# A change to a kernel

A Trainium2 kernel in raw Bass. Each change is traced through the code before it is run; then its result is given, and at the end why.

## The inputs

From the reference program:

~~~python
D_MODEL = 1024
BATCH = 1
SEQ = 256
DEPTH = 1
CHUNK = 64
LEFT_CHUNKS = 8
BAND = (LEFT_CHUNKS + 1) * CHUNK
N_HEADS = 8
HEAD_DIM = 64
ATTN_W = N_HEADS * HEAD_DIM
CONV_W = D_MODEL // 2
CONV_K = 3
MAX_REL_PAST = 256
NUM_REL = (CHUNK - 1) + MAX_REL_PAST + 1
PLE_DIM = 256
N_GROUPS = 4
EXPERTS_PER_GROUP = 8
N_EXPERTS = N_GROUPS * EXPERTS_PER_GROUP
TOP_K = 2
D_EXPERT = 512
BLK = 128
EPS = 1e-6
IN_WIDTHS = [ATTN_W, ATTN_W, ATTN_W, CONV_W, CONV_W, CONV_W, D_MODEL, D_MODEL]
IN_TOTAL = sum(IN_WIDTHS)
SPLITS = [int(v) for v in np.cumsum(IN_WIDTHS)[:-1]]
MEM_LEN = 256
NEG_INF = -1e30
BIG = 1e30
GLA_HEADS = 4
GLA_DK = 64
GLA_DV = 128
GLA_RANK = 16
GLA_TAU = 16.0
GLA_CHUNK = 64
NSA_HEADS = 8
NSA_KV_GROUPS = 2
NSA_HPG = NSA_HEADS // NSA_KV_GROUPS
NSA_DH = 64
CMP_BLOCK = 32
CMP_STRIDE = 16
CMP_HIDDEN = 128
SLC_BLOCK = 64
SLC_TOPK = 16
WINDOW = 512
Q_BLOCK = 128
REL_BUCKETS = 32
REL_MAX_DIST = 2048
XA_HEADS = 4
XA_DH = D_MODEL // XA_HEADS
PEER_HEADS = 8
def setup_inputs(seed=0):
    out = dict(first_inputs(seed))
    for name, value in second_inputs(seed + 1).items():
        if name != "x":
            out[name + "_2"] = value
    return out
def setup_inputs(seed=0):
    import zlib
    import numpy as np
    out = dict(_drawn_inputs(seed))
    spreads = {}
    factors = {'g_q': 4.453,
     'g_k': 8.0,
     'b_group': 4.688,
     'b_router': 6.493,
     'g_ple': 6.606,
     'b_ple_gate': 5.897,
     'norm_mix_2': 2.733,
     'gla_gate_b_2': 2.753,
     'gla_out_norm_2': 4.922,
     'cmp_pos_k_2': 8.0,
     'norm_xattn_2': 8.0,
     'norm_mem_2': 8.0,
     'norm_ffn_2': 23.2,
     'norm_final_2': 7.609,
     'cmp_pos_v_2': 2.942}
    for name, (base, spread) in spreads.items():
        noise = np.random.default_rng([zlib.crc32(name.encode()), seed]).standard_normal(out[name].shape)
        drawn = base * np.exp(spread * noise) if base else spread * noise
        out[name] = jnp.asarray(drawn.astype(out[name].dtype))
    for name, factor in factors.items():
        out[name] = (out[name] * factor).astype(out[name].dtype)
    return out
~~~

## The kernel

This version passes the check below. Parts that the changes do not touch are left out, as marked.

~~~python
from contextlib import ExitStack
import numpy as np
import concourse.bass as bass
from concourse import mybir
F32 = mybir.dt.float32
F32R = mybir.dt.float32r
U32 = mybir.dt.uint32
ALU = mybir.AluOpType
ACT = mybir.ActivationFunctionType
X = mybir.AxisListType.X
P = 128
T = 256
TT = T // P
D = 1024
KT = D // P
# ... lines 16 to 18 left out
DH = 64
REL = 320
EXPERTS = 32
GROUPS = 4
# ... lines 23 to 28 stand in the diff
CMP_STRIDE = 16
CMP_BLOCK = 32
# ... lines 31 to 39 left out
RING = 6
# ... lines 41 to 61 left out
        self.eng, self.sem, self.n = eng, sem, 0
# ... lines 63 to 66 left out
def weight_slots(w):
    def cols(name, a, b):
# ... lines 69 to 71 left out
    first = [[(0, cols("w_in", 512 * j, 512 * j + 512))] for j in range(10)]
# ... lines 73 to 81 left out
def build(nc, w, buckets, out):
    with ExitStack() as ctx:
        def sb(name, shape, dt=F32):
            return ctx.enter_context(nc.sbuf_tensor(name, shape, dt))
        sems = {}
        def S(name):
            if name not in sems:
                sems[name] = ctx.enter_context(nc.semaphore(name))
            return sems[name]
        bank = [ctx.enter_context(nc.psum_tensor(f"bank{i}", [P, 512], F32)) for i in range(8)]
        table_dram = nc.dram_tensor("distance_table", [HEADS, TAB], F32, kind="Internal")
        ident = sb("ident", [P, P])
        mirror = sb("mirror", [P, P])
        ones = sb("ones", [P, P])
        iota = sb("iota", [P, P])
# ... lines 97 to 99 left out
        h = sb("h", [P, TT, D])
        nT = sb("nT", [P, KT, T])
# ... lines 102 to 109 stand in the diff
        route = sb("route", [P, TT, 80])
        top8 = sb("top8", [P, TT, 16])
# ... lines 112 to 114 left out
        fullest = sb("fullest", [P, 1])
        overfull = sb("overfull", [P, 1], mybir.dt.int32)
        gatew = sb("gatew", [P, TT, EXPERTS])
# ... lines 118 to 129 left out
        v_cmp = sb("v_cmp", [N_CMP, 2, DH])
        nsa_gate = sb("nsa_gate", [P, TT, 3 * HEADS])
# ... lines 132 to 138 stand in the diff
        def piece(at, *shape):
            n = int(np.prod(shape))
            assert at + n <= ARENA, (at, shape)
            v = arena[:, at:at + n]
# ... lines 143 to 149 left out
        def scratch(at, *shape):
            return piece(SCR + at, *shape)
# ... lines 152 to 155 left out
        B0 = 3072
# ... lines 157 to 169 left out
        def part(name, at, *shape):
            return nc.alloc_sbuf_tensor_at(name, [P, *shape], F32R, offset=at)
        def scratch_part(name, at, *shape):
            return part(name, arena_at + 4 * (SCR + at), *shape)
        M0 = B0 + 512
# ... lines 175 to 194 stand in the diff
        w_in_hi = scratch_part("w_in_hi", B0 + 3072, 2, KT, T)
# ... lines 196 to 206 stand in the diff
        gqkT = scratch(B0, 4, T)
        gv = scratch(B0 + 1024, TT, 512)
# ... lines 209 to 268 left out
        first, later = weight_slots(w)
        NF = len(first)
        MOE_AT, LATE_AT = NF, NF + 3 * EXPERTS
        landed = [S(f"slot_landed_{r}") for r in range(RING)]
        split_slots = [n for n, pieces in enumerate(first) if len(pieces) > 1]
        def slot_ready(eng, n, i=0):
            extra = sum(1 for m in split_slots if m % RING == n % RING and m <= n)
            eng.wait_ge(landed[n % RING], i * 16 + 16 * (n // RING + 1 + extra))
# ... lines 277 to 281 left out
        phases = {}
# ... lines 283 to 420 left out
            def copy(u):
                nb, n = (units[u]["n"] + P - 1) // P, min(P, units[u]["n"])
                act.wait_ge(S("att_turns"), u0 + u + 1)
                if u >= 2:
                    act.wait_ge(S("att_values"), u0 + u - 1)
                nc.scalar.copy(att_pt[0:n, u % 2, 0:nb, :].rearrange("p b q -> p (b q)"),
                               bank[2 + u % 2][0:n, 0:P * nb]).then_inc(S("att_turned"), 1)
# ... lines 428 to 466 left out
        def norm_pe(pe, tag):
            pe.wait_ge(S("norm_xn"), TT * (NORMS.index(tag) + 1))
            for k in range(KT):
                for t in range(TT):
                    at = T * (k % 2) + P * t
# ... lines 472 to 487 left out
        def project_tok(pe, tag, wv, kt, c0, cols, t, src, bias=None):
# ... lines 489 to 497 left out
        def tile_in(eng, tag):
            n = tile_no[tag]
            eng.wait_ge(S("tile_done"), n + 1)
# ... lines 501 to 509 left out
        def layer_part(p, n, half, which):
            if which == "hi":
                if n < MOE_AT:
# ... lines 513 to 519 stand in the diff
            if p - 2 in portion_done:
                act.wait_ge(*portion_done[p - 2])
            slot_ready(act, n)
            nc.scalar.copy(layer_part(p, n, half, "hi"), layer_part(p, n, half, "whole")).then_inc(S("layer_hi"), 1)
        def layer_act(act, tag, read, before=None):
# ... lines 525 to 527 left out
            for b in range(2):
# ... lines 529 to 531 left out
                nc.scalar.copy(nT_hi[:, 4 * b:4 * b + 4, :], nT[:, 4 * b:4 * b + 4, :]).then_inc(S("nT_hi"), 1)
# ... lines 533 to 541 left out
                nc.vector.tensor_tensor(layer_part(p, n, half, "lo"), layer_part(p, n, half, "whole"),
                                        layer_part(p, n, half, "hi").bitcast(F32), ALU.subtract).then_inc(
                                            S("layer_lo"), 1)
# ... lines 545 to 556 left out
        def layer_products(pe, tag, port, out, operands, biased=False):
            p, n, half = port
            hi, lo = layer_part(p, n, half, "hi"), layer_part(p, n, half, "lo")
# ... lines 560 to 613 left out
        def spread(ap, n):
            return ap.unsqueeze(len(ap.shape)).to_broadcast(list(ap.shape) + [n])
# ... lines 616 to 619 left out
        def _(pe):
# ... lines 621 to 635 left out
            for s in range(2):
                pe.wait_ge(S("qk_normed"), s + 1)
                for m in range(4):
                    for t in range(TT):
                        at = T * (m % 2) + P * t
# ... lines 641 to 670 left out
            nc.tensor.matmul(b[:, 64:64 + EXPERTS], lhsT=earlier[:, :], rhs=picked[:, 1, :], start=True, stop=False)
            nc.tensor.matmul(b[:, 64:64 + EXPERTS], lhsT=ones[:, :], rhs=picked[:, 0, :], start=False, stop=True)
            nc.tensor.matmul(b[:, 128:128 + EXPERTS], lhsT=ones[:, :], rhs=picked[:, 0, :], start=True, stop=False)
            nc.tensor.matmul(b[:, 128:128 + EXPERTS], lhsT=ones[:, :], rhs=picked[:, 1, :], start=False,
# ... lines 675 to 759 stand in the diff
                        n = MOE_AT + 3 * j
                        slot_ready(pe, n, i)
                        slot_ready(pe, n + 1, i)
                        w1v, w3v = slot_view(n, KT, FF), slot_view(n + 1, KT, FF)
                        for f in range(FT):
                            pe.wait_ge(S("moe_hidden"), i * (2 * FT) + (FT * j + f + 1))
                            for part, wv in enumerate((w1v, w3v)):
                                for k in range(KT):
                                    mm = nc.tensor.matmul(bank[f][:, T * part:T * part + T],
# ... lines 769 to 775 stand in the diff
                        for c in range(4):
                            t, half = c // 2, c % 2
                            pe.wait_ge(S("moe_added"), i * 8 + (4 * j + c + 1))
                            for f in range(FT):
                                mm = nc.tensor.matmul(bank[4 + c][:, :], lhsT=hidT[:, f, P * t:P * t + P],
# ... lines 781 to 787 stand in the diff
            for k in range(2):
                for t in range(TT):
# ... lines 790 to 1004 left out
        def _(act):
# ... lines 1006 to 1031 left out
            def read_in1(q):
                if q < 6:
                    for t in range(TT if q % 2 else 0):
                        b = tile_in(act, ("qkv", q // 2, t))
                        nc.scalar.copy(z_tok[:, q // 2, t, :], b[:, :]).then_inc(S("tile_read"), 1)
                    return
                for m in (2 * q - 12, 2 * q - 11):
                    b = tile_in(act, ("in1", m))
                    dst = convT[:, m, :] if m < 12 else sigT[:, m - 12, :]
# ... lines 1041 to 1045 left out
            nc.scalar.activation(qk_stat[:, 1, :], qk_stat[:, 0, :], ACT.Sqrt, bias=eps[:, 0:1],
                                 scale=1.0 / DH).then_inc(S("qk_rms"), 1)
            act.wait_ge(S("bias1_in"), 32)
# ... lines 1049 to 1055 stand in the diff
            act.dma_start(br36[0:1, 0:4], w["b_group"]).then_inc(S("router_in"), 16)
            act.dma_start(br36[0:1, 4:36], w["b_router"]).then_inc(S("router_in"), 16)
            act.dma_start(gain_row[:, :], w["g_ffn"][0].partition_broadcast(P)).then_inc(S("gain_in"), 16)
            norm_act(act, chain, "ffn", h)
            for t in range(TT):
                b = tile_in(act, ("router", t))
                nc.scalar.copy(logit[:, t, 0:36], b[:, 0:36]).then_inc(S("tile_read"), 1)
            act.wait_ge(S("tile_read"), tile_no[("router", 1)] + 1)
            act.sem_inc(S("logits"), 1)
# ... lines 1065 to 1069 left out
            nc.scalar.activation(route[:, :, 18:19], route[:, :, 18:19], ACT.Exp).then_inc(S("second_exp"), 1)
            act.wait_ge(S("xn_gained"), TT)
# ... lines 1072 to 1126 stand in the diff
                        for f in range(FT):
                            act.wait_ge(S("moe_products"), i * (2 * FT) + (FT * j + f + 1))
# ... lines 1129 to 1134 stand in the diff
            nc.scalar.copy(pT[:, :, :].rearrange("p k t -> p (k t)"), bank[0][:, :]).then_inc(S("pT_ready"), 1)
            for j in range(2):
# ... lines 1137 to 1141 left out
            act.sem_inc(S("gate_ready"), 1)
# ... lines 1143 to 1327 left out
        def _(dve):
# ... lines 1329 to 1396 left out
            dve.sem_inc(S("second_gap"), 1)
            dve.wait_ge(S("group_exp"), TT)
            dve.wait_ge(S("second_exp"), 1)
            for t in range(TT):
# ... lines 1401 to 1412 left out
                chain(nc.vector.scalar_tensor_tensor(out=picked[:, t, :], in0=iota[:, 0:EXPERTS],
                                                     scalar=idx8f[:, t, 9:10], in1=picked[:, t, :],
                                                     op0=ALU.is_equal, op1=ALU.add))
            dve.sem_inc(S("picked_ready"), 1)
# ... lines 1417 to 1427 stand in the diff
                chain(nc.vector.scalar_tensor_tensor(out=pl, in0=bank[0][:, 64 * t:64 * t + EXPERTS], scalar=1.0,
# ... lines 1429 to 1506 stand in the diff
                        for f in range(FT):
                            dve.wait_ge(S("moe_silu"), i * (2 * FT) + (FT * j + f + 1))
# ... lines 1509 to 1511 left out
                        for c in range(4):
                            t, half = c // 2, c % 2
                            dve.wait_ge(S("moe_out"), i * 8 + (4 * j + c + 1))
                            hs = h[:, t, 512 * half:512 * half + 512]
                            nc.vector.scalar_tensor_tensor(out=hs, in0=bank[4 + c][:, :],
                                                           scalar=gatew[:, t, bass.ds(i * 2 + j, 1)], in1=hs,
                                                           op0=ALU.mult, op1=ALU.add).then_inc(S("moe_added"), 1)
# ... lines 1519 to 1521 left out
            for j in range(2):
                for t in range(TT):
                    b = tile_in(dve, ("ple", j, t))
                    g = gate_t[:, t, 512 * j:512 * j + 512]
                    hs = h[:, t, 512 * j:512 * j + 512]
# ... lines 1527 to 1543 left out
            for s in range(2):
                for g in range(2):
                    for half in range(2):
                        rows = slice(DH * half, DH * half + DH)
                        kv = bank[s][rows, T * g:T * g + T].rearrange("p (n a) -> p a n", a=CMP_STRIDE)
                        for far in range(2):
                            ins = nc.vector.tensor_tensor(
# ... lines 1551 to 1742 left out
            for c in range(4):
                hs = h[:, c // 2, 512 * (c % 2):512 * (c % 2) + 512]
# ... lines 1745 to 1753 left out
        def _(pool):
# ... lines 1755 to 1779 left out
            nc.gpsimd.tensor_tensor(mask_same[:, :], mask_same[:, :], mask_prev[:, :], ALU.subtract)
            chain(nc.gpsimd.affine_select(out=late_row[:, :], in_=ones[:, 0:1], compare_op=ALU.is_ge, fill=0.0,
# ... lines 1782 to 1797 stand in the diff
                    pool.wait_ge(S("expert_scored"), t - 1)
                nc.gpsimd.tensor_tensor(downT_lo[:, t % 2, :, :].rearrange("p k e -> p (k e)"), down[t % PR],
                                        downT_hi[:, t % 2, :, :].bitcast(F32).rearrange("p k e -> p (k e)"),
                                        ALU.subtract).then_inc(S("down_lo_1"), 1)
            pool.wait_ge(S("phase"), 3 * phases["indices turned"])
# ... lines 1803 to 1809 left out
        def _(sp):
            def load(n, pieces):
                if n >= RING:
                    m = n - RING
                    if m in spent_at:
# ... lines 1815 to 1821 stand in the diff
                    sp.dma_start(dst, src).then_inc(landed[n % RING], 16)
            sp.wait_ge(S("vrows_landed"), 16 * NVROWS)
            sp.wait_ge(S("table_in"), 32)
            sp.wait_ge(S("x_in"), 16)
# ... lines 1826 to 1828 left out
                    w["w2"][0].rearrange("e (k p) n -> e p k n", p=P)]
            for j in range(6):
# ... lines 1831 to 1838 stand in the diff
            for m, pieces in enumerate(later):
# ... lines 1840 to 1842 left out
            sp.wait_ge(S("phase"), 3 * phases["rings free"])
            for t in range(NKEYS):
                if t >= PR:
                    m = t - PR
                    sp.wait_ge(S(f"down_lo_{m % 2}"), m // 2 + 1)
                sp.dma_start(down[t % PR], dn[t]).then_inc(S(f"down_landed_{t % PR}"), 16)
            sp.wait_ge(S("phase"), 3 * phases["scores done"])
            for r in range(PR):
                sp.dma_start(up[r], upt[r]).then_inc(S(f"up_landed_{r}"), 16)
            with sp.Fori(1, NKEYS // PR) as i:
                for r in range(PR):
                    e = bass.ds(i * PR + r, 1)
                    sp.wait_ge(S("up_lo"), i * PR + (r - PR + 1))
                    sp.dma_start(up[r], upt[e].rearrange("a p d -> p (a d)")).then_inc(S(f"up_landed_{r}"), 16)
# ... lines 1857 to 1863 left out
        'norm_final_2']
# ... lines 1865 to 1871 stand in the diff
        if name == "peer_down_2":
            a = np.ascontiguousarray(a.reshape(NKEYS, P, KT, P).transpose(0, 3, 2, 1)).reshape(NKEYS, P, D)
# ... lines 1874 to 1880 left out
~~~

## The check

Each version is built for the chip and then run in the instruction-level simulator with its race detector on. The run must end, and the outputs must be finite and agree with the reference within bounds. A version can fail by a data race, a semaphore race, a deadlock, NaN or inf, wrong values, a read of memory that it has not written, or a refusal by the build. The simulator fills memory that was never written with NaN and refuses most reads of bytes that still belong to an earlier tile. The race detector takes semaphore waits and drains, with what follows from them, as order. Queue order serves between TensorE's matmuls and transposes, except in the row-tile case below; on another engine it does not order a compute instruction's write after an earlier compute instruction's read, whatever the distance. It also counts as data races, when nothing orders them, two engines on one PSUM bank and 32-partition quadrant, reads included; two matmuls from different row tiles of one tiling mode into one bank and quadrant; and two Pool instructions in which different Q7 cores both read or both write the same 16 partitions, the cores being counted from each operand's start partition. A wait on an engine's compute instruction covers its earlier compute instructions. Most reads of SBUF or PSUM bytes last written under another tensor's name are refused, padding included.

## Change 1, to the kernel above

~~~diff
--- before.py
+++ after.py
@@ -23,6 +23,9 @@
 PER_GROUP = EXPERTS // GROUPS
 FF = 512
 FT = FF // P
+SLOTS = 64
+BATCH = 4
+BATCHES = EXPERTS // BATCH
 BUCKETS = 32
 TAB = 512
 N_CMP = 15
@@ -102,8 +105,9 @@
         nT_at = nc.sbuf_base - 4 * KT * T
         stat = sb("stat", [P, 3, TT])
         unit = sb("unit", [P, 3, DEPTH])
-        small = sb("small", [P, 3 * 512])
-        brow = small[0:1, :]
+        small = sb("small", [P, 4 * 512])
+        small_at = nc.sbuf_base - 4 * 4 * 512
+        brow = small[0:1, 0:1536]
         qk_stat = sb("qk_stat", [P, 3, 2 * TT * HEADS])
         br36 = sb("br36", [1, 36])
         logit = sb("logit", [P, TT, 40])
@@ -132,7 +136,7 @@
         gla_stat = sb("gla_stat", [P, 3, TT * GLA_HEADS])
         rel2 = sb("rel2", [BUCKETS, HEADS])
         SCR = SLOT * RING
-        ARENA = SCR + 19456
+        ARENA = SCR + 22784
         arena = sb("arena", [P, ARENA])
         arena_at = nc.sbuf_base - 4 * ARENA
         slot = [arena[:, SLOT * r:SLOT * (r + 1)] for r in range(RING)]
@@ -175,20 +179,21 @@
         picked = scratch(M0, TT, EXPERTS)
         place = scratch(M0 + 64, TT, EXPERTS + 2)
         row_w = scratch(M0 + 136, 1)
+        fold = scratch(M0 + 160, SLOTS)
         xn_lo = scratch_part("xn_lo", 0, TT, D)
+        a1 = scratch(2048, FF)
+        a3 = scratch(2560, FF)
+        hidP = scratch_part("hidP", B0, FT, 2, SLOTS)
         xn_hi = scratch_part("xn_hi", M0 + 256, TT, D)
-        pick = scratch_part("pick", M0 + 2304, 2, TT, P)
-        pickT = scratch_part("pickT", M0 + 2816, TT, P)
-        gathT_hi = scratch_part("gathT_hi", M0 + 3072, KT, P)
-        gathT_lo = scratch_part("gathT_lo", M0 + 4096, KT, P)
-        silu_r = scratch(M0 + 5120, FF)
-        hid_r = scratch(M0 + 5632, FF)
-        hid_rT_hi = scratch_part("hid_rT_hi", M0 + 6144, FT, P)
-        hid_rT_lo = scratch_part("hid_rT_lo", M0 + 6656, FT, P)
-        out_hi = scratch_part("out_hi", M0 + 7168, D)
-        out_lo = scratch_part("out_lo", M0 + 8192, D)
+        pick = part("pick", small_at, 2, TT, BATCH, 2 * SLOTS)
+        pickT = scratch_part("pickT", M0 + 2304, TT, P)
+        gathP = scratch_part("gathP", M0 + 2560, 2, BATCH, KT, 2 * SLOTS)
+        hid = scratch(M0 + 10752, FT * SLOTS)
+        out_hi = scratch_part("out_hi", M0 + 11008, D)
+        out_lo = scratch_part("out_lo", M0 + 12032, D)
         PORTIONS, HI_BUFS = 6, 3
-        w_hi = scratch_part("w_hi", M0 + 9216, HI_BUFS, 4, 512)
+        w_hi = scratch_part("w_hi", M0 + 15104, 2, 4, 512)
+        hi_buf = [scratch_part(f"w_hi_{r}", M0 + 13056 + 2048 * r, 4, 512) for r in range(HI_BUFS)]
         slot_lo = [part(f"slot_lo_{r}", arena_at + 4 * SLOT * r, SLOT) for r in range(RING)]
         nT_hi = scratch_part("nT_hi", 0, KT, T)
         nT_lo = part("nT_lo", nT_at, KT, T)
@@ -196,11 +201,27 @@
         w_in2_hi = [scratch_part("w_in2_hi_0", B0 + 7680, KT, T), scratch_part("w_in2_hi_1", B0 + 14336, KT, T)]
         log_tmp = scratch(2048, 2, T)
         gain_row = scratch(M0 + 9216, D)
-        def portion_of(ring, j, g):
-            v = ring[(MOE_AT + 3 * j + g // 2) % RING]
+        def portion_of(ring, e, g):
+            v = ring[(MOE_AT + 3 * e + g // 2) % RING]
             if g < 4:
                 return v[:, 2048 * (g % 2):2048 * (g % 2) + 2048].rearrange("p (k n) -> p k n", n=512)
             return v[:, :].rearrange("p (k n) -> p k n", n=D)[:, :, 512 * (g % 2):512 * (g % 2) + 512]
+        moe_order = [(0, g) for g in range(4)]
+        for e in range(1, EXPERTS):
+            moe_order += [(e, g) for g in range(4)] + [(e - 1, 4), (e - 1, 5)]
+        moe_order += [(EXPERTS - 1, 4), (EXPERTS - 1, 5)]
+        turn_of = {portion: n for n, portion in enumerate(moe_order)}
+        def hi_of(e, g):
+            return hi_buf[turn_of[e, g] % HI_BUFS][:, :, :]
+        def wait_portion(eng, e, g):
+            if g < 4:
+                eng.wait_ge(S("w13_used"), 4 * e + g + 1)
+            else:
+                eng.wait_ge(S("w2_used"), 2 * e + g - 3)
+        def wait_lo(eng, e, g):
+            eng.wait_ge(S("w_lo"), turn_of[e, g] + 1)
+        def pick_of(e, t):
+            return pick[:, e // BATCH % 2, t, e % BATCH, :]
         p_tok = scratch(B0, TT, 256)
         pT = scratch(B0 + 512, 2, T)
         gate_t = scratch(B0 + 1024, TT, D)
@@ -513,7 +534,7 @@
                     return w_in_hi[:, p % 2, :, :]
                 if n < LATE_AT + 9:
                     return w_in2_hi[p % 2][:, :, :]
-                return w_hi[:, 1 + p % 2, :, :].rearrange("p a b -> p (a b)").rearrange("p (k n) -> p k n", n=T)
+                return w_hi[:, p % 2, :, :].rearrange("p a b -> p (a b)").rearrange("p (k n) -> p k n", n=T)
             ring = (slot if which == "whole" else slot_lo)[n % RING]
             return ring[:, :].rearrange("p (k n) -> p k n", n=512)[:, :, T * half:T * half + T]
         def layer_hi(act, p, n, half):
@@ -675,85 +696,92 @@
                              stop=True).then_inc(S("rows_counted"), 1)
             phase_end(pe, "pe")
             phases["routed"] = phases["pe"]
-            def gather(buf, ks):
-                for k in ks:
+            def gather(g, k):
+                pe.wait_ge(S("pick_ready"), g + 1)
+                if KT * g + k:
+                    pe.wait_ge(S("gath_read"), KT * g + k)
+                for x, xp in enumerate((xn_hi, xn_lo)):
                     for t in range(TT):
-                        for xp in (xn_hi, xn_lo):
-                            mm = nc.tensor.matmul(bank[k // 4][:, P * (k % 4):P * (k % 4) + P],
-                                                  lhsT=xp[:, t, P * k:P * k + P], rhs=pick[:, buf, t, :],
-                                                  start=t == 0 and xp is xn_hi, stop=t == TT - 1 and xp is xn_lo)
-                if k == KT - 1:
-                    mm.then_inc(S("gathered"), 1)
-            def scatter(i, j, t):
-                if t == 0:
-                    pe.wait_ge(S("out_lo"), i * 4 + (2 * j + 2))
-                    pe.wait_ge(S("turned_pick"), i * 2 + (j + 1))
-                for c in (2 * t, 2 * t + 1):
-                    if c >= 2:
-                        pe.wait_ge(S("row_added"), i * 8 + (4 * j + c - 1))
+                        mm = nc.tensor.matmul(bank[0][:, T * x:T * x + T], lhsT=xp[:, t, P * k:P * k + P],
+                                              rhs=pick[:, g % 2, t, :, 0:SLOTS], start=t == 0, stop=t == TT - 1)
+                mm.then_inc(S("gathered"), 1)
+            def portion(e, g, dst, stationary):
+                pe.wait_ge(S("w_hi"), turn_of[e, g] + 1)
+                for k in range(4):
+                    nc.tensor.matmul(dst, lhsT=stationary(k), rhs=hi_of(e, g)[:, k, :],
+                                     start=k == 0 and g in (0, 2, 4, 5), stop=False)
+                wait_lo(pe, e, g)
+                for k in range(4):
+                    mm = nc.tensor.matmul(dst, lhsT=stationary(k), rhs=portion_of(slot_lo, e, g)[:, k, :], start=False,
+                                          stop=k == 3 and g in (1, 3, 4, 5))
+                mm.then_inc(S("w13_used" if g < 4 else "w2_used"), 1)
+            def hidden(e, g):
+                if g == 0:
+                    pe.wait_ge(S("gath_read"), KT * (e // BATCH + 1))
+                if e >= 2 and g % 2 == 0:
+                    pe.wait_ge(S("out_lo"), 2 * (e - 2) + g // 2 + 1)
+                portion(e, g, bank[2 + g // 2][:, :],
+                        lambda k: gathP[:, e // BATCH % 2, e % BATCH, 4 * (g % 2) + k, :])
+            def expert_rows(e, half):
+                pe.wait_ge(S("hid_lo"), e + 1)
+                pe.wait_ge(S(("a1_ready", "a3_ready")[half]), min(e + 2, EXPERTS))
+                portion(e, 4 + half, bank[2 + half][:, :], lambda f: hidP[:, f, :, :].rearrange("p a s -> p (a s)"))
+            def fold_halves(e):
+                if e:
+                    pe.wait_ge(S("turned_pick"), e)
+                for x, (v, name) in enumerate(((a1, "a1_ready"), (a3, "a3_ready"))):
+                    pe.wait_ge(S(name), e + 1)
+                    for f in range(FT):
+                        mm = nc.tensor.matmul(bank[1][:, T * x + SLOTS * f:T * x + SLOTS * f + SLOTS],
+                                              lhsT=v[:, P * f:P * f + P], rhs=fold, start=True, stop=True)
+                mm.then_inc(S("folded"), 1)
+            def scatter(e, t):
+                pe.wait_ge(S("out_lo"), 2 * e + 2)
+                pe.wait_ge(S("turned_pick"), e + 1)
+                for half in range(2):
                     for op in (out_hi, out_lo):
-                        mm = nc.tensor.matmul(bank[6 + c % 2][:, :], lhsT=pickT[:, t, :],
-                                              rhs=op[:, 512 * (c % 2):512 * (c % 2) + 512], start=op is out_hi,
-                                              stop=op is out_lo)
-                    mm.then_inc(S("scattered"), 1)
-            def portion(i, j, g, dst, lhs_hi, lhs_lo, wait_lhs_lo, first, last):
-                at = (PORTIONS * j + g) % HI_BUFS
-                lo = portion_of(slot_lo, j, g)
-                pe.wait_ge(S("w_hi"), i * (2 * PORTIONS) + (PORTIONS * j + g + 1))
-                for k in range(4):
-                    nc.tensor.matmul(dst, lhsT=lhs_hi(k), rhs=w_hi[:, at, k, :], start=first and k == 0, stop=False)
-                wait_lhs_lo()
-                for k in range(4):
-                    nc.tensor.matmul(dst, lhsT=lhs_lo(k), rhs=w_hi[:, at, k, :], start=False, stop=False)
-                if g < 4:
-                    pe.wait_ge(S("w13_lo"), i * 8 + (4 * j + g + 1))
-                else:
-                    pe.wait_ge(S("w2_lo"), i * 4 + (2 * j + g - 3))
-                for k in range(4):
-                    mm = nc.tensor.matmul(dst, lhsT=lhs_hi(k), rhs=lo[:, k, :], start=False, stop=last and k == 3)
-                mm.then_inc(S("portion_used"), 1)
-            def expert(i, j):
-                def hidden(g):
-                    k0 = 4 * (g % 2)
-                    portion(i, j, g, bank[2 + g // 2][:, :], lambda k: gathT_hi[:, k0 + k, :],
-                            lambda k: gathT_lo[:, k0 + k, :],
-                            lambda: pe.wait_ge(S("gathT_lo"), i * 4 + (2 * j + 2)), g % 2 == 0, g % 2 == 1)
-                pe.wait_ge(S("gathT_hi"), i * 4 + (2 * j + 2))
-                pe.wait_ge(S("hid_ready"), i * 2 + (j + 1))
-                hidden(0)
-                hidden(1)
-                scatter(i, j, 0)
-                hidden(2)
-                scatter(i, j, 1)
-                hidden(3)
+                        mm = nc.tensor.matmul(bank[4 + 2 * t + half][:, :], lhsT=pickT[:, t, :],
+                                              rhs=op[:, 512 * half:512 * half + 512], start=e == 0 and op is out_hi,
+                                              stop=e == EXPERTS - 1 and op is out_lo, skip_group_check=True)
+                mm.then_inc(S("scattered"), 1)
+            def turn_pick(e):
+                pe.wait_ge(S("hid_ready"), e + 1)
                 for t in range(TT):
-                    nc.tensor.transpose(bank[5][:, P * (t + 1):P * (t + 2)], pick[:, j, t, :].bitcast(F32), ident[:, :])
+                    nc.tensor.transpose(bank[1][:, P * (t + 1):P * (t + 2)], pick_of(e, t).bitcast(F32), ident[:, :])
                 for t in range(TT):
-                    mm = nc.tensor.matmul(bank[5][:, 0:1], lhsT=pick[:, j, t, :].bitcast(F32),
-                                          rhs=gatew[:, t, bass.ds(i * 2 + j, 1)], start=t == 0, stop=t == TT - 1)
+                    mm = nc.tensor.matmul(bank[1][:, 0:1], lhsT=pick_of(e, t).bitcast(F32), rhs=gatew[:, t, e:e + 1],
+                                          start=t == 0, stop=t == TT - 1)
                 mm.then_inc(S("pick_turned"), 1)
-                pe.wait_ge(S("pick_ready"), i * 2 + (j + 2))
-                gather((j + 1) % 2, range(4))
-                pe.wait_ge(S("hid_ready"), i * 2 + (j + 2))
-                pe.wait_ge(S("hid_rT_lo"), i * 2 + (j + 1))
-                for f in range(FT):
-                    mm = nc.tensor.transpose(bank[4][:, P * f:P * f + P], hid_r[:, P * f:P * f + P], ident[:, :])
-                mm.then_inc(S("hid_turned"), 1)
-                gather((j + 1) % 2, range(4, KT))
-                pe.wait_ge(S("hid_rT_hi"), i * 2 + (j + 1))
-                for half in range(2):
-                    pe.wait_ge(S("row_added"), i * 8 + (4 * j + 3 + half))
-                    portion(i, j, 4 + half, bank[6 + half][:, :], lambda f: hid_rT_hi[:, f, :],
-                            lambda f: hid_rT_lo[:, f, :],
-                            lambda: pe.wait_ge(S("hid_rT_lo"), i * 2 + (j + 2)), True, True)
             over = pe.value_load(overfull[0:1, 0:1], min_val=0, max_val=1)
             with pe.If(over < 1):
-                gather(0, range(KT))
-                with pe.Fori(0, EXPERTS // 2) as i:
-                    for j in range(2):
-                        expert(i, j)
+                for k in range(KT):
+                    gather(0, k)
+                for e in range(EXPERTS):
+                    hidden(e, 0)
+                    hidden(e, 1)
+                    if e >= 2:
+                        scatter(e - 2, 0)
+                    hidden(e, 2)
+                    if e >= 2:
+                        scatter(e - 2, 1)
+                    hidden(e, 3)
+                    if e:
+                        turn_pick(e - 1)
+                        expert_rows(e - 1, 0)
+                        expert_rows(e - 1, 1)
+                    ahead = e // BATCH + 1 < BATCHES
+                    if ahead:
+                        gather(e // BATCH + 1, 2 * (e % BATCH))
+                    fold_halves(e)
+                    if ahead:
+                        gather(e // BATCH + 1, 2 * (e % BATCH) + 1)
                 for t in range(TT):
-                    scatter(EXPERTS // 2, 0, t)
+                    scatter(EXPERTS - 2, t)
+                turn_pick(EXPERTS - 1)
+                for half in range(2):
+                    expert_rows(EXPERTS - 1, half)
+                for t in range(TT):
+                    scatter(EXPERTS - 1, t)
             with pe.Else():
                 with pe.Fori(0, EXPERTS // 2) as i:
                     for j in range(2):
@@ -769,7 +797,7 @@
                                                           lhsT=wv[:, k, P * f:P * f + P], rhs=nT[:, k, :],
                                                           start=k == 0, stop=k == KT - 1)
                             mm.then_inc(S("moe_products"), 1)
-                        pe.drain().then_inc(S("portion_used"), 4)
+                        pe.drain().then_inc(S("w13_used"), 4)
                         slot_ready(pe, n + 2, i)
                         w2v = slot_view(n + 2, FT, D)
                         pe.wait_ge(S("moe_hidden"), i * (2 * FT) + FT * (j + 2))
@@ -781,7 +809,7 @@
                                                       rhs=w2v[:, f, 512 * half:512 * half + 512],
                                                       start=f == 0, stop=f == FT - 1)
                             mm.then_inc(S("moe_out"), 1)
-                        pe.drain().then_inc(S("portion_used"), 2)
+                        pe.drain().then_inc(S("w2_used"), 2)
             phase_end(pe, "pe")
             norm_pe(pe, "ple")
             pe.wait_ge(S("ple_in"), 32)
@@ -1049,7 +1077,6 @@
             phase_end(act, "act")
             attention_act(act, ATT1, units_block1())
             phase_end(act, "act")
-            act.dma_start(brow[0:1, 0:D], w["b_ple_gate"]).then_inc(S("ple_in"), 16)
             phase_end(act, "act")
             act.dma_start(wgr[:, :, 0:4], w["w_group"][0].rearrange("(k p) n -> p k n", p=P)).then_inc(S("router_in"), 16)
             act.dma_start(wgr[:, :, 4:36], w["w_router"][0].rearrange("(k p) n -> p k n", p=P)).then_inc(S("router_in"), 16)
@@ -1072,55 +1099,75 @@
             nc.scalar.copy(xn_hi[:, :, :], xn[:, :, :]).then_inc(S("xn_hi"), 1)
             phase_end(act, "act")
             over = act.value_load(overfull[0:1, 0:1], min_val=0, max_val=1)
-            def weight_hi(i, j, g):
-                slot_ready(act, MOE_AT + 3 * j + g // 2, i)
-                if not (isinstance(i, int) and PORTIONS * (2 * i + j) + g < HI_BUFS):
-                    act.wait_ge(S("portion_used"), i * (2 * PORTIONS) + (PORTIONS * j + g - HI_BUFS + 1))
-                nc.scalar.copy(w_hi[:, (PORTIONS * j + g) % HI_BUFS, :, :],
-                               portion_of(slot, j, g)).then_inc(S("w_hi"), 1)
-            def gathered_hi(i, j):
-                act.wait_ge(S("gathered"), i * 2 + (j + 1))
-                for b in range(2):
-                    nc.scalar.copy(gathT_hi[:, 4 * b:4 * b + 4, :].rearrange("p k s -> p (k s)"),
-                                   bank[b][:, :]).then_inc(S("gathT_hi"), 1)
-            def expert_act(i, j, last):
-                nxt = (i + 1, 0) if j else (i, 1)
-                weight_hi(i, j, 3)
-                act.wait_ge(S("portion_used"), i * (2 * PORTIONS) + (PORTIONS * j + 2))
-                act.wait_ge(S("hid_ready"), i * 2 + (j + 1))
-                nc.scalar.activation(silu_r[:, :], bank[2][:, :], ACT.Silu).then_inc(S("silu_ready"), 1)
-                weight_hi(i, j, 4)
-                weight_hi(i, j, 5)
-                if not last:
-                    weight_hi(*nxt, 0)
-                act.wait_ge(S("hid_turned"), i * 2 + (j + 2))
-                nc.scalar.copy(hid_rT_hi[:, :, :].rearrange("p f s -> p (f s)"), bank[4][:, :]).then_inc(
-                    S("hid_rT_hi"), 1)
-                act.wait_ge(S("pick_turned"), i * 2 + (j + 1))
-                act.wait_ge(S("scattered"), i * 8 + (4 * j + 4))
-                act.wait_ge(S("out_lo"), i * 4 + (2 * j + 2))
-                nc.scalar.copy(row_w[:, :], bank[5][:, 0:1])
-                nc.scalar.copy(pickT[:, :, :].rearrange("p t s -> p (t s)"), bank[5][:, P:3 * P]).then_inc(
+            def weight_hi(n):
+                if n >= len(moe_order):
+                    return
+                e, g = moe_order[n]
+                slot_ready(act, MOE_AT + 3 * e + g // 2)
+                if n >= HI_BUFS:
+                    wait_portion(act, *moe_order[n - HI_BUFS])
+                nc.scalar.copy(hi_of(e, g), portion_of(slot, e, g)).then_inc(S("w_hi"), 1)
+            def gather_out(g, k):
+                act.wait_ge(S("gathered"), KT * g + k + 1)
+                nc.scalar.copy(gathP[:, g % 2, :, k, :].rearrange("p e (x s) -> p x e s", x=2),
+                               bank[0][:, :].rearrange("p (x e s) -> p x e s", x=2, e=BATCH)).then_inc(S("gath_read"), 1)
+            def rows_hi(e, half):
+                wait_portion(act, e, 4 + half)
+                act.wait_ge(S("turned_pick"), e + 1)
+                if e:
+                    act.wait_ge(S("scattered"), 2 * e)
+                nc.scalar.activation(out_hi[:, 512 * half:512 * half + 512], bank[2 + half][:, :], ACT.Copy,
+                                     scale=row_w[:, 0:1]).then_inc(S("out_hi"), 1)
+            def pick_out(e):
+                act.wait_ge(S("pick_turned"), e + 1)
+                if e:
+                    act.wait_ge(S("scattered"), 2 * e)
+                    act.wait_ge(S("out_lo"), 2 * e)
+                nc.scalar.copy(row_w[:, :], bank[1][:, 0:1])
+                nc.scalar.copy(pickT[:, :, :].rearrange("p t s -> p (t s)"), bank[1][:, P:3 * P]).then_inc(
                     S("turned_pick"), 1)
-                gathered_hi(i, j + 1)
-                if not last:
-                    weight_hi(*nxt, 1)
-                act.wait_ge(S("turned_pick"), i * 2 + (j + 2))
+            def half_out(e, x):
+                wait_portion(act, e, 2 * x + 1)
+                if e:
+                    act.wait_ge(S("folded"), e)
+                nc.scalar.copy((a1, a3)[x], bank[2 + x][:, :]).then_inc(S(("a1_ready", "a3_ready")[x]), 1)
+            with act.If(over < 1):
+                for n in range(HI_BUFS):
+                    weight_hi(n)
+                for k in range(KT):
+                    gather_out(0, k)
+                for e in range(EXPERTS):
+                    n = turn_of[e, 0] + HI_BUFS
+                    weight_hi(n)
+                    half_out(e, 0)
+                    weight_hi(n + 1)
+                    weight_hi(n + 2)
+                    half_out(e, 1)
+                    if e:
+                        pick_out(e - 1)
+                    weight_hi(n + 3)
+                    if e:
+                        rows_hi(e - 1, 0)
+                        weight_hi(n + 4)
+                        rows_hi(e - 1, 1)
+                    ahead = e // BATCH + 1 < BATCHES
+                    if ahead:
+                        gather_out(e // BATCH + 1, 2 * (e % BATCH))
+                    if e:
+                        weight_hi(n + 5)
+                    act.wait_ge(S("folded"), e + 1)
+                    if e:
+                        act.wait_ge(S("hid_lo"), e)
+                    nc.scalar.activation(hid, bank[1][:, 0:T], ACT.Silu).then_inc(S("silu_ready"), 1)
+                    if ahead:
+                        gather_out(e // BATCH + 1, 2 * (e % BATCH) + 1)
+                    act.wait_ge(S("hid_ready"), e + 1)
+                    if e:
+                        wait_portion(act, e - 1, 5)
+                    nc.scalar.copy(hidP[:, :, 0, :], hid.rearrange("p (f s) -> p f s", f=FT)).then_inc(S("hid_hi"), 1)
+                pick_out(EXPERTS - 1)
                 for half in range(2):
-                    act.wait_ge(S("portion_used"), i * (2 * PORTIONS) + (PORTIONS * j + 5 + half))
-                    nc.scalar.activation(out_hi[:, 512 * half:512 * half + 512], bank[6 + half][:, :], ACT.Copy,
-                                         scale=row_w[:, 0:1]).then_inc(S("out_hi"), 1)
-                if not last:
-                    weight_hi(*nxt, 2)
-            with act.If(over < 1):
-                for g in range(HI_BUFS):
-                    weight_hi(0, 0, g)
-                gathered_hi(0, 0)
-                with act.Fori(0, EXPERTS // 2 - 1) as i:
-                    for j in range(2):
-                        expert_act(i, j, False)
-                for j in range(2):
-                    expert_act(EXPERTS // 2 - 1, j, j == 1)
+                    rows_hi(EXPERTS - 1, half)
             with act.Else():
                 with act.Fori(0, EXPERTS // 2) as i:
                     for j in range(2):
@@ -1129,6 +1176,7 @@
                             act.wait_ge(S("moe_hidden"), i * (2 * FT) + (FT * j + f + 1))
                             nc.scalar.activation(silu_h[:, f, :], bank[f][:, 0:T], ACT.Silu).then_inc(S("moe_silu"), 1)
             phase_end(act, "act")
+            act.dma_start(brow[0:1, 0:D], w["b_ple_gate"]).then_inc(S("ple_in"), 16)
             act.dma_start(p_tok[:, :, :], w["p"][0, 0].rearrange("(t p) d -> p t d", p=P)).then_inc(S("ple_in"), 16)
             norm_act(act, chain, "ple", h)
             act.wait_ge(S("p_turned"), 1)
@@ -1417,11 +1465,6 @@
             dve.wait_ge(S("gain_in"), 16)
             for t in range(TT):
                 nc.vector.tensor_tensor(xn[:, t, :], xn[:, t, :], gain_row[:, :], ALU.mult).then_inc(S("xn_gained"), 1)
-            chain(nc.vector.memset(silu_r[:, :], 0.0))
-            for zeros in (out_hi[:, 0:512], out_hi[:, 512:D], out_lo[:, 0:512], out_lo[:, 512:D],
-                          pickT[:, :, :].rearrange("p t s -> p (t s)")):
-                nc.vector.tensor_copy(zeros, silu_r[:, 0:zeros.shape[1]])
-            nc.vector.memset(place[:, :, EXPERTS:EXPERTS + 2], -1.0)
             dve.wait_ge(S("rows_counted"), 1)
             for t in range(TT):
                 pl = place[:, t, 0:EXPERTS]
@@ -1429,78 +1472,63 @@
                                                      in1=picked[:, t, :], op0=ALU.add, op1=ALU.mult))
                 chain(nc.vector.tensor_scalar(pl, pl, -1.0, None, ALU.add))
             chain(nc.vector.tensor_reduce(fullest[:, :], bank[0][:, 128:128 + EXPERTS], X, ALU.max))
-            chain(nc.vector.tensor_scalar(overfull[:, :], fullest[:, :], float(P), None, ALU.is_gt))
-            def one_hot(buf, column):
-                for t in range(TT):
-                    ins = nc.vector.tensor_scalar(pick[:, buf, t, :], iota[:, :], place[:, t, column], None,
-                                                  ALU.is_equal)
+            chain(nc.vector.tensor_scalar(overfull[:, :], fullest[:, :], float(SLOTS), None, ALU.is_gt))
+            def one_hots(g):
+                for x in range(2):
+                    ins = nc.vector.tensor_tensor(
+                        pick[:, g % 2, :, :, SLOTS * x:SLOTS * x + SLOTS],
+                        iota[:, 0:SLOTS].unsqueeze(1).unsqueeze(1).to_broadcast([P, TT, BATCH, SLOTS]),
+                        spread(place[:, :, BATCH * g:BATCH * g + BATCH], SLOTS), ALU.is_equal)
                 ins.then_inc(S("pick_ready"), 1)
-            for name in ("hid_ready", "hid_rT_lo", "hid_turned", "turned_pick"):
-                dve.sem_inc(S(name), 1)
-            dve.sem_inc(S("out_lo"), 2)
-            one_hot(0, slice(0, 1))
-            one_hot(1, slice(1, 2))
+            one_hots(0)
+            one_hots(1)
+            nc.vector.tensor_tensor(fold, ident[:, 0:SLOTS], ident[:, SLOTS:P], ALU.add)
             dve.wait_ge(S("xn_hi"), 1)
             nc.vector.tensor_tensor(xn_lo[:, :, :], xn[:, :, :], xn_hi[:, :, :].bitcast(F32), ALU.subtract)
             dve.sem_inc(S("moe_hidden"), FT)
             dve.sem_inc(S("moe_added"), 4)
             phase_end(dve, "dve")
             over = dve.value_load(overfull[0:1, 0:1], min_val=0, max_val=1)
-            def add_rows(i, j):
-                for c in range(4):
-                    dve.wait_ge(S("scattered"), i * 8 + (4 * j + c + 1))
-                    hs = h[:, c // 2, 512 * (c % 2):512 * (c % 2) + 512]
-                    nc.vector.tensor_tensor(hs, hs, bank[6 + c % 2][:, :], ALU.add).then_inc(S("row_added"), 1)
-            def weight_lo(i, j, g):
-                dve.wait_ge(S("w_hi"), i * (2 * PORTIONS) + (PORTIONS * j + g + 1))
-                nc.vector.tensor_tensor(portion_of(slot_lo, j, g), portion_of(slot, j, g),
-                                        w_hi[:, (PORTIONS * j + g) % HI_BUFS, :, :].bitcast(F32),
-                                        ALU.subtract).then_inc(S("w13_lo"), 1)
-            def gathered_lo(i, j):
-                for b in range(2):
-                    dve.wait_ge(S("gathT_hi"), i * 4 + (2 * j + b + 1))
-                    v = [x[:, 4 * b:4 * b + 4, :].rearrange("p k s -> p (k s)") for x in (gathT_lo, gathT_hi)]
-                    nc.vector.tensor_tensor(v[0], bank[b][:, :], v[1].bitcast(F32), ALU.subtract).then_inc(
-                        S("gathT_lo"), 1)
-            def output_lo(i, j, half):
-                dve.wait_ge(S("out_hi"), i * 4 + (2 * j + half + 1))
+            def weight_lo(n):
+                if n >= len(moe_order):
+                    return
+                e, g = moe_order[n]
+                dve.wait_ge(S("w_hi"), n + 1)
+                nc.vector.tensor_tensor(portion_of(slot_lo, e, g), portion_of(slot, e, g), hi_of(e, g).bitcast(F32),
+                                        ALU.subtract).then_inc(S("w_lo"), 1)
+            def rows_lo(e, half):
+                dve.wait_ge(S("out_hi"), 2 * e + half + 1)
                 cols = slice(512 * half, 512 * half + 512)
-                nc.vector.scalar_tensor_tensor(out=out_lo[:, cols], in0=bank[6 + half][:, :], scalar=row_w[:, 0:1],
+                nc.vector.scalar_tensor_tensor(out=out_lo[:, cols], in0=bank[2 + half][:, :], scalar=row_w[:, 0:1],
                                                in1=out_hi[:, cols].bitcast(F32), op0=ALU.mult,
                                                op1=ALU.subtract).then_inc(S("out_lo"), 1)
-            def expert_dve(i, j, last):
-                nxt = (i + 1, 0) if j else (i, 1)
-                weight_lo(i, j, 3)
-                add_rows(i, j)
-                dve.wait_ge(S("silu_ready"), i * 2 + (j + 1))
-                dve.wait_ge(S("hid_turned"), i * 2 + (j + 1))
-                dve.wait_ge(S("portion_used"), i * (2 * PORTIONS) + (PORTIONS * j + 4))
-                nc.vector.tensor_tensor(hid_r[:, :], silu_r[:, :], bank[3][:, :], ALU.mult).then_inc(S("hid_ready"), 1)
-                dve.wait_ge(S("hid_rT_hi"), i * 2 + (j + 1))
-                v = [x[:, :, :].rearrange("p f s -> p (f s)") for x in (hid_rT_lo, hid_rT_hi)]
-                nc.vector.tensor_tensor(v[0], bank[4][:, :], v[1].bitcast(F32), ALU.subtract).then_inc(
-                    S("hid_rT_lo"), 1)
-                if not last:
-                    weight_lo(*nxt, 0)
-                gathered_lo(i, j + 1)
-                dve.wait_ge(S("pick_turned"), i * 2 + (j + 1))
-                one_hot(j, bass.ds(i * 2 + (j + 2), 1))
-                output_lo(i, j, 0)
-                if not last:
-                    weight_lo(*nxt, 1)
-                output_lo(i, j, 1)
-                if not last:
-                    weight_lo(*nxt, 2)
             with dve.If(over < 1):
-                for g in range(HI_BUFS):
-                    weight_lo(0, 0, g)
-                gathered_lo(0, 0)
-                with dve.Fori(0, EXPERTS // 2 - 1) as i:
-                    for j in range(2):
-                        expert_dve(i, j, False)
-                for j in range(2):
-                    expert_dve(EXPERTS // 2 - 1, j, j == 1)
-                add_rows(EXPERTS // 2, 0)
+                weight_lo(0)
+                for e in range(EXPERTS):
+                    n = turn_of[e, 0] + 1
+                    weight_lo(n)
+                    weight_lo(n + 1)
+                    weight_lo(n + 2)
+                    weight_lo(n + 3)
+                    if e and e % BATCH == 0 and e // BATCH + 1 < BATCHES:
+                        dve.wait_ge(S("pick_turned"), e)
+                        one_hots(e // BATCH + 1)
+                    if e:
+                        weight_lo(n + 4)
+                        rows_lo(e - 1, 0)
+                        weight_lo(n + 5)
+                        rows_lo(e - 1, 1)
+                    dve.wait_ge(S("silu_ready"), e + 1)
+                    nc.vector.tensor_tensor(hid, hid, bank[1][:, T:2 * T], ALU.mult).then_inc(S("hid_ready"), 1)
+                    dve.wait_ge(S("hid_hi"), e + 1)
+                    nc.vector.tensor_tensor(hidP[:, :, 1, :], hid.rearrange("p (f s) -> p f s", f=FT),
+                                            hidP[:, :, 0, :].bitcast(F32), ALU.subtract).then_inc(S("hid_lo"), 1)
+                for half in range(2):
+                    rows_lo(EXPERTS - 1, half)
+                dve.wait_ge(S("scattered"), 2 * EXPERTS)
+                for c in range(4):
+                    hs = h[:, c // 2, 512 * (c % 2):512 * (c % 2) + 512]
+                    nc.vector.tensor_tensor(hs, hs, bank[4 + c][:, :], ALU.add)
             with dve.Else():
                 with dve.Fori(0, EXPERTS // 2) as i:
                     for j in range(2):
@@ -1782,16 +1810,6 @@
                                           base=-(CMP_BLOCK - 1), pattern=[[0, 1]], channel_multiplier=1))
             nc.gpsimd.memset(bias1[0:64, :, 0:64], NEG)
             pool.drain().then_inc(S("consts"), 1)
-            pool.wait_ge(S("phase"), 3 * phases["routed"])
-            over = pool.value_load(overfull[0:1, 0:1], min_val=0, max_val=1)
-            with pool.If(over < 1):
-                with pool.Fori(0, EXPERTS // 2) as i:
-                    for j in range(2):
-                        for g in (4, 5):
-                            pool.wait_ge(S("w_hi"), i * (2 * PORTIONS) + (PORTIONS * j + g + 1))
-                            nc.gpsimd.tensor_tensor(portion_of(slot_lo, j, g), portion_of(slot, j, g),
-                                                    w_hi[:, (PORTIONS * j + g) % HI_BUFS, :, :].bitcast(F32),
-                                                    ALU.subtract).then_inc(S("w2_lo"), 1)
             for t in range(1, NKEYS // 2, 2):
                 pool.wait_ge(S("down_hi"), t + 1)
                 if t >= 2:
@@ -1815,7 +1833,7 @@
                         sp.wait_ge(S("tile_done"), spent_at[m])
                     else:
                         e, kind = (m - MOE_AT) // 3, (m - MOE_AT) % 3
-                        sp.wait_ge(S("portion_used"), PORTIONS * e + 2 * kind + 2)
+                        wait_portion(sp, e, 2 * kind + 1)
                 for at, src in pieces:
                     kt, width = src.shape[1], src.shape[2]
                     dst = slot[n % RING][:, at:at + kt * width].rearrange("p (k n) -> p k n", n=width)
@@ -1831,8 +1849,10 @@
                 load(MOE_AT + j, [(0, tabs[j % 3][j // 3])])
             with sp.Fori(1, EXPERTS // 2) as i:
                 for j in range(6):
-                    sp.wait_ge(S("portion_used"),
-                               i * (2 * PORTIONS) + (PORTIONS * (j // 3 - 2) + 2 * (j % 3) + 2))
+                    if j % 3 < 2:
+                        sp.wait_ge(S("w13_used"), i * 8 + (4 * (j // 3 - 2) + 2 * (j % 3) + 2))
+                    else:
+                        sp.wait_ge(S("w2_used"), i * 4 + (2 * (j // 3 - 2) + 2))
                     src = tabs[j % 3][bass.ds(i * 2 + j // 3, 1)].rearrange("e p k n -> p (e k) n")
                     dst = slot[(MOE_AT + j) % RING].rearrange("p (k n) -> p k n", n=src.shape[2])
                     sp.dma_start(dst, src).then_inc(landed[(MOE_AT + j) % RING], 16)
@@ -1865,7 +1885,7 @@
 def kernel(**inputs):
     import concourse.bacc as _bacc
     from concourse.bass_utils import run_bass_kernel_spmd as _run
-    nc = _bacc.Bacc("TRN2", target_bir_lowering=False, num_devices=1)
+    nc = _bacc.Bacc("TRN2", target_bir_lowering=False, num_devices=1, dynamic_dma_scratch_size=1024)
     arrays, args = {}, {}
     for name in _INS:
         a = np.ascontiguousarray(inputs[name])
~~~

### Trace

1. The hunks in order.
- Constants: `SLOTS` 64, `BATCH` 4, `BATCHES` 8.
- `small` grows to 2048 floats, with `brow` its first 1536 in row 0. `ARENA` grows by 3328 floats.
- Scratch is laid out anew: `fold`, `a1`, `a3`, `hidP`, `pick` (over `small`), `gathP`, `hid`, `out_*`, `w_hi`, three `hi_buf`.
- Helpers `moe_order`, `turn_of`, `hi_of`, `wait_portion`, `wait_lo`, `pick_of`. The late layers use `w_hi[p % 2]`.
- PE: gathers into bank 0, folds and turned picks in bank 1, hidden and rows in banks 2 and 3, scatter summed over all experts in banks 4 to 7. `portion_used` is split into `w13_used` and `w2_used`.
- ACT: the `b_ple_gate` load moves after the experts, and the fast branch is unrolled.
- DVE: the seeds and zeroing go, `overfull` is taken against 64, and the fast branch is unrolled.
- Pool: its low-half block goes, so DVE makes every low half and counts it on `w_lo`.
- SP: waits use the split counters. Build: DMA scratch becomes 1024 bytes.

2. Space. `ARENA` adds 3328 × 4 = 13312 bytes and `small` adds 2048, together 15360. The Trainium skill gives the descriptor scratch as 16 KiB per partition; 16384 − 1024 = 15360. The sum balances to the byte.

3. Layout, with M0 = 3584.
- `xn_lo` 0..2048, `a1` to 2560, `a3` to 3072, `hidP` (512) to 3584.
- `picked` to 3648, `place` to 3716, `row_w` 3720, `fold` 3744..3808, `xn_hi` 3840..5888, `pickT` to 6144.
- `gathP` (2·4·8·128 = 8192) to 14336, `hid` to 14592, `out_hi` to 15616, `out_lo` to 16640, `hi_buf` to 22784 = 19456 + 3328.

Nothing live among the experts overlaps. `pick` needs 2·2·4·128 = 2048 floats, exactly `small`.

4. Does the one-hot fold compute the right thing? `gathP` holds 64 rows from `xn_hi`, then 64 from `xn_lo`. `fold` has ones at p = s and p = 64 + s, so the fold matmul adds both halves and turns them to [ff, slot]. `hidP` stacks hi and lo again; `pick` repeats its 64 columns, so `row_w` and `pickT` serve both halves and the scatter sums them. An unchosen token has place −1 and matches nothing. The arithmetic holds.

5. Do PSUM groups clear each other? Banks 4 to 7 receive only scatters, with `start` at e = 0 and `out_hi`, one group per bank. In banks 2 and 3, `hidden(e, 0)` for e ≥ 2 waits `out_lo` ≥ 2(e−2)+1, so rows e−2 have left bank 2. `expert_rows(e−1, 0)` waits `a1_ready` ≥ e+1, so the hidden values of e have left it. For bank 1, `fold_halves(e)` waits `turned_pick` ≥ e and `turn_pick(e)` waits `hid_ready` ≥ e+1. Closed.

6. Is `row_w` overwritten on ACT while an earlier activation still reads it? `pick_out(e)` waits `out_lo` ≥ 2e, and DVE reaches that only after `out_hi` 2e. `pickT` is guarded by `scattered` ≥ 2e, and `hid` by `hid_lo` ≥ e. `one_hots(g+1)` at e = 4g waits `pick_turned` ≥ 4g. These waits order the reuses.

7. Does the moved `brow` load meet `pick`? It follows `phase_end(act, "act")`, and `ple_in` still gets two increments of 16 for `pe.wait_ge(S("ple_in"), 32)`. The body of `phase_end` is left out; the printed lines show nothing against it.

8. Portion numbering. `moe_order` holds (0,0..3) at 0..3. For e ≥ 1, (e,0) is at 4 + 6(e−1), followed by three more and then (e−1,4), (e−1,5). For e = 31: (31,0..3) at 184..187, (30,4) and (30,5) at 188 and 189. The closing pair (31,4), (31,5) is at 190 and 191. Length 4 + 186 + 2 = 192.

9. Does ACT make all 192 high halves? Before the loop: 0, 1, 2. At e = 0, n = 3: 3..6. At e = 1, n = 7: 7..12. At e = 16, (16,0) = 94 and n = 97: 97..102. At e = 31, n = 187: 187..191, and 192 returns by `if n >= len(moe_order)`. `w_hi` can reach 192.

10. Does DVE make all 192 low halves? `weight_lo(0)` precedes the loop, and `n = turn_of[e, 0] + 1`. At e = 0, n = 1: 1..4. At e = 1, n = 5: 5..10. At e = 16, n = 95: 95..100. At e = 31, n = 185: `weight_lo(n)` to `weight_lo(n + 3)` give 185..188, `weight_lo(n + 4)` 189, `weight_lo(n + 5)` 190. After the loop come only `rows_lo(EXPERTS - 1, half)`, the wait on `scattered`, and the adds. So the calls number 1 + 4 + 31·6 = 191, and turn 191 is never made.

11. Does anything need it? `expert_rows(31, 1)` calls `portion(31, 5, ...)`, which runs `wait_lo(pe, 31, 5)`: `w_lo` ≥ 191 + 1 = 192. The only printed increment of `w_lo` is in `weight_lo`, and Pool's former share is removed. `w_lo` stops at 191. PE stands there; `w2_used` never reaches 64. ACT then waits in `rows_hi(31, 1)`, DVE in `rows_lo(31, 1)` on `out_hi` 64, and no engine can advance.

12. Could that branch be skipped? It runs when no expert has more than 64 of 256 tokens. 512 choices over 32 experts average 16, so the fast branch is likely, though the enlarged `b_router` and `b_group` can skew the load. The Else branch does not use `w_lo` and adds `w13_used` 4 and `w2_used` 2 per expert, which the SP waits match.

13. Do earlier experts stall or race first? At e = 0, `weight_lo(4)` needs `w_hi` 5; ACT makes it after `half_out(0, 0)`, which needs `w13_used` 2, and low halves 0 and 1 are already available. At e = 31 everything before the last portion has its count. A `hi_buf` is rewritten only after its portion was used, and PE had waited for the low half by then. Nothing fails sooner.

14. Weighing: the missing 192nd low half stops PE on every schedule of the fast branch, at the last portion of the last expert. The one escape is an overfull expert choosing the other branch. The forecast is a hang.

Verdict before the run: it deadlocks (chance of passing: 8 in 100).

### Result

The version deadlocked.

~~~text
DeadlockException: Deadlock detected!
simulate(): machine quiescent with 19 timeline(s) still parked — deadlock:
  The program has branches, so an instruction said to be still to come may never run.
  Core 0: PE is stuck at I-5028 (Matmult, kernel.py:715): w_lo (Sem141
~~~

## Trying a fix

Steps 10 and 11 found it. The message's PE, Matmult at I-5028 and `w_lo` match the wait for 192; the message is cut before any count. A repair has to supply `weight_lo(191)` on DVE before `rows_lo(EXPERTS - 1, half)`, since those rows depend on the missing portion.

~~~diff
--- before.py
+++ after.py
@@ -1524,4 +1524,5 @@
                     nc.vector.tensor_tensor(hidP[:, :, 1, :], hid.rearrange("p (f s) -> p f s", f=FT),
                                             hidP[:, :, 0, :].bitcast(F32), ALU.subtract).then_inc(S("hid_lo"), 1)
+                weight_lo(turn_of[EXPERTS - 1, 5])
                 for half in range(2):
                     rows_lo(EXPERTS - 1, half)
~~~

The added call has turn 191 and raises `w_lo` to 192. It needs `w_hi` 192, which ACT reaches at e = 31 by `weight_hi(n + 4)`, before DVE's closing rows. The slot and its high buffer stay in place until PE uses the portion, so no new race appears. The space is unchanged. What remains is a fault in the last rows, the moved load or the later layers, which the deadlock could have hidden. Chance of passing: 82 in 100.

The patched version passed the check.

The pass confirms the count of 192 on `w_lo` and shows no second fault that the check sees; the patched version was not run on a chip. The patch cures the fault, gives up no part of the change and adds no wait beyond that portion's own.

"those rows depend on the missing portion" holds only for `rows_lo(31, 1)`. `rows_lo(31, 0)` needs turn 190, so the call could also stand between the two. ACT's side needs no mending.

## Why change 1 failed

The rule comes from the code: `wait_ge` passes only at a count that the increments reach. Before the change, DVE made the low halves of g = 0 to 3 and Pool made those of 4 and 5, each on its own counter, so DVE's tail owed none of the last two. On a chip (not run) the same wait is unsatisfiable, which the Trainium skill's page on debugging hangs lists as a usual cause of a hang.

The trace in hindsight. The forecast was right, by the real cause. Steps 10 and 11 decided it. Recounted, the order in step 8, the high halves in step 9 and the layout in step 3 hold too. Step 1 is wrong in two details of its DVE and Pool entries: DVE makes every low half but the last, as step 10 counts, and not all the seeds go, since the lines that seed `moe_hidden` and `moe_added` stay.

The result settles step 12's doubt, since PE stood in the fast branch. The patched version, which adds one line after the expert loop, bears out step 13's claim that nothing stalls sooner, and shows that steps 2 to 7 hide no fault that the check sees. Step 7 rested on the left-out body of `phase_end`. Step 12's likely branch was an estimate from an average of 16 tokens per expert.

To carry over. When a loop is unrolled into a software pipeline whose engines run ahead by different amounts, count each engine's calls over prologue, loop and tail against the length of the order list, and compare the last wait with that count. Here one engine began three turns ahead and reached the end, while the other began one turn ahead and stopped one short.
